# A change to a kernel

A Trainium2 kernel in raw Bass. Each change is traced through the code before it is run; then its result is given, and at the end why.

## The inputs

From the reference program:

~~~python
D_MODEL = 1024
BATCH = 1
SEQ = 256
DEPTH = 2
CHUNK = 64
PLE_DIM = 256
N_A = DEPTH // 2
N_B = DEPTH - N_A
POOL_WINDOWS = (2, 4, 8, 16)
N_POOL_GROUPS = len(POOL_WINDOWS)
POOL_GROUP_DIM = D_MODEL // N_POOL_GROUPS
POOL_WMAX = max(POOL_WINDOWS)
SB_HEADS = 16
SB_HEAD_DIM = D_MODEL // SB_HEADS
SB_SCALE = SB_HEAD_DIM ** -0.5
Q_BLOCK = 128
EPS = 1e-6
MLA_HEADS = 8
MLA_NOPE = 64
MLA_ROPE = 32
MLA_V = 64
MLA_QK = MLA_NOPE + MLA_ROPE
MLA_Q_RANK = 256
MLA_KV_RANK = 128
ROPE_THETA = 10000.0
MOBA_HEADS = 8
MOBA_HEAD_DIM = 64
MOBA_W = MOBA_HEADS * MOBA_HEAD_DIM
MOBA_BLOCK = 256
MOBA_TOPK = 3
MOBA_Q_CHUNK = 16
S5_GROUP = 16
S5_GROUPS = D_MODEL // S5_GROUP
S5_STATE = 64
S5_CHUNK = 128
DT_MIN = 1e-3
DT_MAX = 1e-1
D_FF = 4 * D_MODEL
N_EVEN = (DEPTH + 1) // 2
N_ODD = DEPTH // 2
IN_SIZES = [MLA_Q_RANK, MLA_KV_RANK, MLA_ROPE, MOBA_W, MOBA_W, MOBA_W]
IN_COLS = sum(IN_SIZES)
IN_SPLITS = [int(v) for v in np.cumsum(IN_SIZES)[:-1]]
def setup_inputs(seed=0):
    out = dict(first_inputs(seed))
    for name, value in second_inputs(seed + 1).items():
        if name != "x":
            out[name + "_2"] = value
    return out
def setup_inputs(seed=0):
    import zlib
    import numpy as np
    out = dict(_drawn_inputs(seed))
    spreads = {}
    factors = {'a_norm': 2.715,
     'a_scale': 3.822,
     'kv_norm': 5.144,
     'k_norm': 8.0,
     'b_norm': 5.034,
     'b_q_norm': 8.0,
     'mix_norm_g_2': 6.69,
     'g_cq_2': 8.0,
     'g_ckv_2': 8.0,
     'g_qn_mla_2': 8.0,
     'g_kn_mla_2': 8.0,
     'g_qn_moba_2': 8.0,
     'g_kn_moba_2': 8.0,
     'lam_re_2': 64.0,
     'lam_im_2': 34.816,
     'log_dt_2': 39.88,
     'b_re_2': 46.808,
     'b_im_2': 50.288,
     'c_re_2': 48.664,
     'c_im_2': 51.8,
     'ffn_norm_g_2': 8.0}
    for name, (base, spread) in spreads.items():
        noise = np.random.default_rng([zlib.crc32(name.encode()), seed]).standard_normal(out[name].shape)
        drawn = base * np.exp(spread * noise) if base else spread * noise
        out[name] = __import__('jax').numpy.asarray(drawn.astype(out[name].dtype))
    for name, factor in factors.items():
        out[name] = (out[name] * factor).astype(out[name].dtype)
    return out
~~~

## The kernel

This version passes the check below. Parts that the changes do not touch are left out, as marked.

~~~python
from contextlib import ExitStack
import concourse.bass as bass
from concourse import mybir
F32 = mybir.dt.float32
BF16 = mybir.dt.bfloat16
F32R = mybir.dt.float32r
ALU = mybir.AluOpType
ACT = mybir.ActivationFunctionType
AX_X = mybir.AxisListType.X
P = 128
S, D = 256, 1024
NT = S // P
# ... lines 13 to 20 left out
MH, MQK, MNOPE, MROPE = 8, 96, 64, 32
# ... lines 22 to 26 left out
FC = 8
NB = FC * 2 * 4 * GI
# ... lines 29 to 31 left out
FS = tuple(2 * QS[m % 4] + m // 4 for m in range(FC))
UG_BLOCKS = (0, 2, 1, 3)
AHEAD = 3
MOBA_TURNS = {4: ("qmoba", 0), 5: ("qmoba", 1), 6: ("kmoba", 0), 7: ("kmoba", 1)}
BIG = -1.0e30
LAG = 2
HID_BANKS = (2, 2)
# ... lines 39 to 45 stand in the diff
            "d_skip": 8, "g_cq": 2, "g_ckv": 1, "k_norm": 1, "q_norm": 1, "qn_mla": 1, "kn_mla": 1,
            "qn_moba": 1, "kn_moba": 1}
VEC_AT = {}
for _n, _k in VEC_ROWS.items():
    VEC_AT[_n] = sum(VEC_ROWS[m] for m in VEC_AT)
NVEC = sum(VEC_ROWS.values())
CONST_COLS = {"ident": 128, "tneg": 128, "skip_at": 128, "mask_st": 128, "mask_ts": 128, "cos": 32, "sin": 32,
# ... lines 53 to 58 left out
def constants():
# ... lines 60 to 64 left out
    put("ident", np.eye(P))
# ... lines 66 to 85 left out
class Units:
    def __init__(self):
        self.at, self.bank, self.before, self.by, self.count = {}, [], [], [], []
        self.last, self.turn, self.banks, self.high = {}, 0, list(range(8)), {}
    def add(self, name, freed_by, bank=None):
        if freed_by == "av":
            self.high[name] = len(self.high) + 1
            freed_by = "v"
        if bank is None:
            bank = self.banks[self.turn % len(self.banks)]
            self.turn += 1
        q = len(self.bank)
        assert name not in self.at, name
        self.at[name] = q
        self.bank.append(bank)
        self.before.append(self.last.get(bank))
        self.by.append(freed_by)
        self.count.append(self.by.count(freed_by))
        self.last[bank] = q
    def done(self, name):
        return self.at[name] + 1
    def emptied(self, name):
        return self.count[self.at[name]]
    def freed_in_order(self, names):
        counts = sorted(self.count[self.at[name]] for name in names)
        for name, count in zip(names, counts):
# ... lines 112 to 130 left out
def plan():
# ... lines 132 to 185 left out
    u.banks, u.turn = [4, 5, 6, 7], 0
    u.add(("rmap", 0), "v", bank=0)
    for b in range(5):
        if b < 4:
            u.add(("ug", b), "v", bank=4 + b)
        if b >= 2:
# ... lines 192 to 197 stand in the diff
            u.add(("state_out", n), "v" if n == 2 else "a", bank=n)
    for b in range(4):
        u.add(("state_outT", b), "a")
    u.banks, u.turn = list(range(8)), 0
    for h in range(2):
        gemm(u, ("val", h), 1, "v")
        if h:
            turned_in_two(u, ("ffn", 1), (0, 1))
# ... lines 206 to 268 left out
    def add(name, parts, reader):
        out.append((name, parts, reader))
# ... lines 271 to 311 left out
def program(nc, w, out):
# ... lines 313 to 331 left out
    with ExitStack() as ctx:
        def sb(name, shape, dt=F32):
            return ctx.enter_context(nc.sbuf_tensor(name, shape, dt))
        def sem(name):
            return ctx.enter_context(nc.semaphore(name))
        ps = [ctx.enter_context(nc.psum_tensor(f"bank{i}", [P, 512], F32)) for i in range(8)]
        x = sb("x", [P, NT, D])
        h = sb("h", [P, NT, D])
        sp_hi = nc.alloc_sbuf_tensor_at("sp_hi", [P, 4, 384], F32R, offset=nc.sbuf_base)
        sp_lo = nc.alloc_sbuf_tensor_at("sp_lo", [P, 4, 384], F32R, offset=nc.sbuf_base + 4 * KC * S)
        hT = sb("hT", [P, 2, KC, S], F32R)
        hT_hi, hT_lo = hT[:, 0], hT[:, 1]
        ple_rows = nc.alloc_sbuf_tensor_at("ple_rows", [P, 2, D], F32, offset=nc.sbuf_base)
        xg_at = nc.alloc_sbuf_tensor_at("xg_at", [P, 8 * S], F32, offset=nc.sbuf_base)
        hidT_hi = sb("hidT_hi", [P, 4, S], F32R)
        hidT_lo = sb("hidT_lo", [P, 4, S], F32R)
        work = sb("work", [P, 12288])
        aux = sb("aux", [P, 5504])
        ring = sb("ring", [P, RING, BLK])
        split_at = nc.sbuf_base
        whi = sb("whi", [P, PARTS, BLK // 2], F32R)
        wlo = sb("wlo", [P, PARTS, BLK // 2], F32R)
        spare = nc.alloc_sbuf_tensor_at("spare", [P, 2, PARTS, BLK // 2], F32, offset=split_at)
        sig = sb("sig", [P, 2, 512])
        pT = sb("pT", [P, 2, 2, S])
        tneg_r = nc.alloc_sbuf_tensor_at("tneg_r", [P, P], F32R, offset=nc.sbuf_base)
        vrows = sb("vrows", [NVEC, P])
        vcols = sb("vcols", [P, NVEC])
        cst = sb("cst", [P, NCONST])
        bf = sb("bf", [P, 3, P], BF16)
        allneg = sb("allneg", [P, P])
        inv = sb("inv", [P, 2, NT])
        half_neg = sb("half_neg", [P, 32])
        ssq = sb("ssq", [P, 6, NT])
        ms = sb("ms", [P, 6, NT])
        rstd = sb("rstd", [P, 6, NT])
        ssh = sb("ssh", [P, 32])
        msh = sb("msh", [P, 32])
        rsh = sb("rsh", [P, 32])
        lowss = sb("lowss", [P, 4])
        lowms = sb("lowms", [P, 4])
        lowr = sb("lowr", [P, 4])
        nmax = sb("nmax", [P, 2, MH, NT])
        den = sb("den", [P, 2, MH, NT])
        rden = sb("rden", [P, 2, MH, NT])
        pa = sb("pa", [P, 2 * GQ, L + 1])
# ... lines 378 to 383 stand in the diff
        fade8 = sb("fade8", [P, GQ])
        block_landed = [[sem(f"block_landed{i}{half}") for half in "ab"] for i in range(RING)]
        (pe_done, act_emptied, dve_emptied, tables_landed, p_landed, pools_landed, vecs_landed,
         masks_ready, gains_ready, x_updated, ssq_ready, ms_ready, rstd_ready, headms_ready, headr_ready,
         heads_normed, logs_ready, sp_ready, lowms_ready, lowr_ready, max_ready, f2_done, halves_ready,
         dt_ready, zr_ready, exp_ready, angle_ready, sin_ready, s5_landed, inputs_scaled,
         injects_made, readouts_made, zeros_ready, zeros_stored, x_chunked, rows_ready, skips_scaled, states_ready,
         regrouped, waves_turned, waves_ready, fades_ready, gelu_ready,
         act_step, dve_step, pool_step, out_stored) = (
            sem(n) for n in (
                "pe_done", "act_emptied", "dve_emptied", "tables_landed", "p_landed",
# ... lines 395 to 401 left out
        val_landed = [sem(f"val_landed{b}") for b in range(2)]
        toep_landed = [sem(f"toep_landed{s}") for s in range(4)]
        readout_stored, taps_stored = ([sem(f"{n}_stored{b}") for b in range(2)] for n in ("readout", "taps"))
        x_half_landed = [sem(f"x_half_landed{b}") for b in range(2)]
        piece_landed = [sem(f"piece_landed{kk}") for kk in range(4)]
        ident_landed, piece_high, piece_low = (sem(n) for n in ("ident_landed", "piece_high", "piece_low"))
        ple_landed, lam_landed = sem("ple_landed"), sem("lam_landed")
        high_made, low_made, high_turned, inv_ready, gelu_high, relu_ready, first_used, exps_ready = (
# ... lines 410 to 415 stand in the diff
        def half_of(g):
            name = split_names[g // 2]
            n = size[name] // 2
            return name, slice(n * (g % 2), n * (g % 2) + n), (slice(None), g % PARTS, slice(0, n))
        def raw_rows(g):
            name, cols, _ = half_of(g)
# ... lines 422 to 432 left out
        ident, tneg = const("ident"), const("tneg")
# ... lines 434 to 455 left out
        junk = xg_at[:, 0:1024]
# ... lines 457 to 464 left out
        prods = aux[:, 4864:5376].rearrange("p (n k c) -> p n k c", n=4, k=4)
        scaled = work[:, 4096:6144].rearrange("p (n f c) -> p n f c", n=4, f=FC)
        s5_gain = work[:, 10240:10752].rearrange("p (f c) -> p f c", f=FC)
        xch = aux[:, 1024:3072].rearrange("p (j n) -> p j n", j=L)
        xg = xg_at[:, :].rearrange("p (l i j) -> p l i j", l=16, j=L)
        ug = work[:, 2048:4096].rearrange("p (g c) -> p g c", g=G)
# ... lines 471 to 476 stand in the diff
        toep_slot = [(2 * order["val", 0] + part) % PARTS for part in range(2)]
        val_rows = work[:, 4096:8192].rearrange("p (b n) -> p b n", b=2)
        rmap = row_scales[:, 0:NC]
        rrow = row_scales[:, NC:2 * NC].rearrange("p (t c) -> p t c", t=NT)
        yc = work[:, 0:2048].rearrange("p (f j n) -> p f j n", f=2, j=L)
# ... lines 482 to 484 left out
        def _(sp):
            def toep_in(part, pairs=(0, 1)):
                if part == 0:
# ... lines 488 to 491 left out
                for b in range(2):
                    sp.wait_ge(taps_stored[b], 16 * (part + 1))
                for pair in pairs:
                    for s in range(4):
                        rows = bass.AP(tensor=w["scratch_taps"].tensor, ap=[[1024, GI], [64, L], [1, 512]],
                                       offset=((2 * part + pair) * P + 32 * s) * 1024 + 64)
                        if part or pair:
                            sp.wait_ge(toep_landed[s], 16 * (2 * part + pair))
                        sp.dma_start(spare[:, pair, toep_slot[part], 512 * s:512 * s + 512], rows)\
# ... lines 501 to 516 left out
            for n, (name, parts, _) in enumerate(blocks):
# ... lines 518 to 524 left out
                if name == ("readout", 1):
# ... lines 526 to 528 left out
                    for t in range(NT):
                        for nb in range(2):
                            sp.wait_ge(dve_emptied, u.emptied(("acc", 0, 2 * t + nb)))
# ... lines 532 to 563 left out
                if name[0] == "readout":
                    for b in range(2):
                        sp.wait_ge(readout_stored[b], 32 * (name[1] + 1))
                    for q, (at, src) in enumerate(parts):
# ... lines 568 to 572 left out
                        if name[1] and q == 1:
                            sp.wait_ge(pe_done, done(("inject", 3)))
# ... lines 575 to 587 left out
            for k, (t, c0, c1) in enumerate(OUT_PIECES):
                sp.wait_ge(dve_emptied, u.emptied(("acc", 1, k)))
# ... lines 590 to 592 left out
        def _(pe):
            def begin(name):
                before = u.before[u.at[name]]
                if before is not None and u.by[before] == "a":
                    pe.wait_ge(act_emptied, u.count[before])
                elif before is not None:
                    pe.wait_ge(dve_emptied, u.count[before])
                return bank(name)
            def emptied(name):
                if u.by[u.at[name]] == "a":
                    pe.wait_ge(act_emptied, u.emptied(name))
                else:
                    pe.wait_ge(dve_emptied, u.emptied(name))
# ... lines 606 to 672 left out
            pe.transpose(b[:, 0:NVEC], vrows[:, :], ident[0:NVEC, 0:NVEC]).then_inc(pe_done, 1)
# ... lines 674 to 745 left out
            def stick_logits(c):
                pair = [begin(("logits", 2 * c + odd)) for odd in range(2)]
# ... lines 748 to 837 left out
            def moba_scores(i):
                pair = [begin(("scores", i + odd)) for odd in range(2)]
# ... lines 840 to 1023 left out
            def tap_product(n):
                b = begin(("toep", n))
                part, half = n // 2, n % 2
                wt = [spare[:, pair, toep_slot[part], :].rearrange("p (s j m h o) -> p s j m h o", s=4, j=L, m=2, h=GH)
                      for pair in range(2)]
                for s in range(4):
                    for q in range(4):
                        rows = slice(32 * QS[q], 32 * QS[q] + 32)
                        last = pe.matmul(b[rows, s * P:(s + 1) * P].rearrange("p (j o) -> p j o", j=L),
                                         ug[:, GQ * half + 8 * QS[q] + 4 * part + s, :], wt[q // 2][:, s, :, q % 2, half, :],
                                         start=(s == 0), stop=False, skip_group_check=True)
                last.then_inc(pe_done, 1)
            def read_out(part, halves, quarters):
                wr = weights(("readout", part), 32, P)
                for s in range(4):
                    for r in range(2):
                        for half in halves:
                            rows = slice(GP * half, GP * half + GP)
                            for q in quarters:
                                to = slice(32 * QS[q], 32 * QS[q] + 32)
                                last = pe.matmul(bank(("state_out", 2 * part + half))[to, s * P:(s + 1) * P],
                                                 states[rows, 8 * (4 * part + q) + 4 * r + s, :], wr[rows, 8 * q + 4 * r + s, :],
                                                 start=False, stop=(r == 1), skip_group_check=True)
                            if s == 3 and r == 1 and q == 3:
                                last.then_inc(pe_done, 1)
            def state_turn(n):
                b = begin(("state_outT", n))
                half = n // 2
                for part in range(2):
                    emptied(("state_out", 2 * part + half))
# ... lines 1054 to 1061 stand in the diff
            for part in range(2):
                for s in range(4):
                    pe.wait_ge(toep_landed[s], 32 * (part + 1))
                for half in range(GH):
                    tap_product(2 * part + half)
# ... lines 1067 to 1077 stand in the diff
                    pe.wait_ge(states_ready, 3)
                    weights_here(("readout", 1))
                    read_out(1, (0, 1), (2, 3))
            for n in range(4):
                state_turn(n)
            for hh in range(2):
# ... lines 1084 to 1088 left out
        def _(act):
            steps_done = [0]
            def link(ins):
                steps_done[0] += 1
                ins.then_inc(act_step, 1)
                act.wait_ge(act_step, steps_done[0])
            def filled(name):
                act.wait_ge(pe_done, done(name))
                return bank(name)
            def copy_out(name, dst, src=None, scale=1.0, func=ACT.Copy):
                b = filled(name)
                act.activation(dst, b[:, :] if src is None else src, func, scale=scale).then_inc(act_emptied, 1)
            def turned_out(stage, pairs, units=(1, 3), width=P):
                for k in units:
                    b = filled(("T", stage, k))
                    for n, (dst, name, one) in enumerate(pairs):
                        if name is None:
                            ins = act.activation(dst[0:width, 2 * k:2 * k + 2, :].rearrange("p c s -> p (c s)"),
                                                 b[0:width, :], ACT.Copy)
                            continue
                        for cc in range(2):
                            c = 2 * k + cc
                            ins = act.activation(dst[0:width, c, :], b[0:width, cc * S:cc * S + S], ACT.Copy,
                                                 scale=gain(name, 0 if one else c, width))
                    ins.then_inc(act_emptied, 1)
            def turned_high(stage, name, units=range(4)):
                for k in units:
                    b = filled(("T", stage, k))
                    if name is None:
                        ins = act.activation(hT_hi[:, 2 * k:2 * k + 2, :].rearrange("p c s -> p (c s)"), b[:, :], ACT.Copy)
                    else:
                        for cc in range(2):
                            ins = act.activation(hT_hi[:, 2 * k + cc, :], b[:, cc * S:cc * S + S], ACT.Copy,
                                                 scale=gain(name, 2 * k + cc))
                    ins.then_inc(high_turned, 1)
            def fill(g):
# ... lines 1125 to 1138 left out
                if name[0] in gained:
                    for kk in range(4):
                        n = slice(512 * kk, 512 * kk + 512)
                        ins = act.activation(whi[at][:, n], ring[:, slot[name], cols][:, n], ACT.Copy,
                                             scale=gain(gained[name[0]], 4 * (g % 2) + kk))
                    ins.then_inc(high_made, 1)
# ... lines 1145 to 1166 left out
            act.wait_ge(dve_emptied, u.emptied("vec"))
# ... lines 1168 to 1350 left out
            def hidden_high(layer, n):
# ... lines 1352 to 1354 left out
                for k in range(2):
                    if HID_BANKS[layer] == 4:
                        act.wait_ge(hid_made, 2 * (FB * layer + n) + k + 1)
                    else:
                        act.wait_ge(dve_emptied, u.emptied((("f1", layer, n), 0, k)))
                    act.activation(to[:, 2 * k:2 * k + 2, :], hid[:, 2 * k:2 * k + 2, :], ACT.Copy).then_inc(hid_high, 1)
            def mlp(layer, m):
# ... lines 1362 to 1364 left out
                for i in range(FB + 1):
# ... lines 1366 to 1386 left out
                    if layer == 0 and i == 5:
                        act.preload_act_table_set("silu_and_others")
                        act.wait_ge(waves_turned, 1)
                        act.activation(waves[:, :, :], waves[:, :, :], ACT.Sin, scale=6.283185).then_inc(waves_ready, 1)
# ... lines 1391 to 1400 left out
            for t in range(NT):
                for nb in range(2):
                    act.wait_ge(dve_emptied, u.emptied(("acc", 0, 2 * t + nb)))
# ... lines 1404 to 1415 left out
            for n in (0, 1, 3):
# ... lines 1417 to 1419 left out
                part, half = n // 2, n % 2
# ... lines 1421 to 1459 left out
        def _(dve):
            steps_done = [0]
            def link(ins):
                steps_done[0] += 1
                ins.then_inc(dve_step, 1)
                dve.wait_ge(dve_step, steps_done[0])
            def filled(name):
                dve.wait_ge(pe_done, done(name))
                return bank(name)
            def emptied(name):
                dve.wait_ge(act_emptied, u.emptied(name))
            def turned_out(stage, pairs, units=(0, 2), width=P, chunks=8):
                for k in units:
                    b = filled(("T", stage, k))
                    for n, (dst, name, one) in enumerate(pairs):
                        if name is None:
                            ins = dve.tensor_copy(dst[0:width, 2 * k:2 * k + 2, :].rearrange("p c s -> p (c s)"),
                                                  b[0:width, :])
                            continue
                        for cc in range(min(2, chunks - 2 * k)):
                            c = 2 * k + cc
                            ins = dve.tensor_scalar(dst[0:width, c, :], b[0:width, cc * S:cc * S + S],
                                                    gain(name, 0 if one else c, width), None, ALU.mult)
                    ins.then_inc(dve_emptied, 1)
            def turned_low(stage, name, units=range(4)):
                for k in units:
                    b = bank(("T", stage, k))
                    dve.wait_ge(high_turned, u.high[("T", stage, k)])
                    for cc in range(2):
                        c = 2 * k + cc
                        ins = dve.scalar_tensor_tensor(out=hT_lo[:, c, :], in0=b[:, cc * S:cc * S + S],
                                                       scalar=1.0 if name is None else gain(name, c), in1=hT_hi[:, c, :],
                                                       op0=ALU.mult, op1=ALU.subtract)
                    ins.then_inc(dve_emptied, 1)
            def fill(g):
                name, cols, at = half_of(g)
                dve.wait_ge(high_made, g + 1)
                if name[0] in gained:
                    for kk in range(4):
                        n = slice(512 * kk, 512 * kk + 512)
                        ins = dve.scalar_tensor_tensor(out=wlo[at][:, n], in0=ring[:, slot[name], cols][:, n],
                                                       scalar=gain(gained[name[0]], 4 * (g % 2) + kk),
                                                       in1=whi[at][:, n], op0=ALU.mult, op1=ALU.subtract)
                    ins.then_inc(low_made, 1)
                    return
                dve.tensor_tensor(wlo[at], raw_rows(g), whi[at], ALU.subtract).then_inc(low_made, 1)
# ... lines 1506 to 1509 left out
            def refill_piece(name, half, kk):
# ... lines 1511 to 1514 left out
                ins = dve.tensor_tensor(wlo[at][:, n], raw_rows(g)[:, n], whi[at][:, n], ALU.subtract)
                if kk == 3:
                    ins.then_inc(low_made, 1)
# ... lines 1518 to 1524 left out
            def add_to_x(stage, nb_at, nb, t):
                b = filled((stage, nb, t))
                xs = x[:, t, nb_at * 512:(nb_at + 1) * 512]
                dve.tensor_tensor(xs, xs, b[:, :], ALU.add).then_inc(dve_emptied, 1)
            def s5_angles():
# ... lines 1530 to 1539 left out
                both, turns, o = lam[:, 10:12, :], lam[:, 12:14, :], lam[:, 6:8, :]
                link(dve.tensor_copy(lam[:, 11, :], lam[:, 4, :]))
                link(dve.tensor_scalar(turns, both, 1 / tau, magic, ALU.mult, ALU.add))
                link(dve.tensor_scalar(turns, turns, magic, None, ALU.subtract))
                link(dve.scalar_tensor_tensor(out=o, in0=turns, scalar=-c1, in1=both, op0=ALU.mult, op1=ALU.add))
# ... lines 1545 to 1550 left out
                link(dve.tensor_scalar(lam[:, 11, :], lam[:, 11, :], magic, None, ALU.subtract))
                link(dve.tensor_tensor(turn8[:, :], lam[:, 10, :], lam[:, 11, :], ALU.subtract))
            def waves_made(step):
                quarter, whole = (waves[:, n, :].rearrange("p (x c) -> p x c", c=NC) for n in range(2))
                if step == 0:
                    link(dve.tensor_tensor(whole, const("ramp").unsqueeze(1).broadcast_to([P, GQ, NC]),
                                           turn8[:, :].unsqueeze(2).broadcast_to([P, GQ, NC]), ALU.mult))
# ... lines 1558 to 1561 left out
                link(dve.tensor_scalar(fades, fades, 12582912.0, None, ALU.subtract))
                ins = dve.tensor_tensor(v, v, fades, ALU.subtract)
                if step == 1:
                    link(ins)
                else:
                    ins.then_inc(waves_turned, 1)
            def scaled_chunks(n):
                b = filled(("ug", n))
# ... lines 1570 to 1595 stand in the diff
                        one, two = (v[:, r, m].rearrange("p m (q c) -> p m q c", c=NC)[:, :, :, 0:NC - 1]
                                    for v in (spun, crossed))
                        to = states[:, 32 * pair:32 * pair + 32, :].rearrange("p (m r q) c -> p r m q c", m=4, r=2)[:, r, m, :, 1:NC]
                        ins = dve.tensor_tensor(to, one, two, op)
                    ins.then_inc(states_ready, 1)
                    dve.wait_ge(states_ready, (2 if m.start == 0 else 3) if pair else 1)
            def s5_powers():
# ... lines 1603 to 1627 left out
                link(dve.tensor_tensor(e2, e2, lam[:, 4, :], ALU.subtract))
                dve.tensor_tensor(lam[:, 6, :], c, b2, ALU.mult)
                dve.tensor_tensor(lam[:, 7, :], e2, b2, ALU.mult)
                for m in (1, 2, 4):
                    ar, ai = re[:, 0:m, :], im[:, 0:m, :]
                    br, bi = (v[:, m - 1:m, :].broadcast_to([P, m, GQ]) for v in (re, im))
                    for n, (p1, p2) in enumerate(((ar, br), (ai, bi), (ar, bi), (ai, br))):
                        ins = dve.tensor_tensor(prods[:, n, 0:m, :], p1, p2, ALU.mult)
                    link(ins)
                    dve.tensor_tensor(re[:, m:2 * m, :], prods[:, 0, 0:m, :], prods[:, 1, 0:m, :], ALU.subtract)
                    link(dve.tensor_tensor(im[:, m:2 * m, :], prods[:, 2, 0:m, :], prods[:, 3, 0:m, :], ALU.add))
            def s5_inputs():
# ... lines 1640 to 1648 left out
                both = bb[:, 0:NB].rearrange("p (f r q i) -> p f r q i", f=FC, r=2, q=4)
# ... lines 1650 to 1661 left out
                dve.tensor_tensor(halves[:, :, 0, :], scaled[:, 0], scaled[:, 1], ALU.subtract).then_inc(inputs_scaled, 1)
                dve.tensor_tensor(halves[:, :, 1, :], scaled[:, 2], scaled[:, 3], ALU.add).then_inc(inputs_scaled, 1)
            def s5_inject(f):
# ... lines 1665 to 1675 left out
                for r in range(2):
                    other = b[:, 4 - 4 * r:8 - 4 * r].unsqueeze(3).broadcast_to([P, 4, GI, L])
                    dve.tensor_tensor(at[:, 4 * r:4 * r + 4], ai[:, 4 * r:4 * r + 4], other, ALU.mult)
                link(dve.tensor_tensor(to, ar, b.unsqueeze(3).broadcast_to([P, 8, GI, L]), ALU.mult))
                dve.tensor_tensor(injects[f], injects[f], t2, ALU.add).then_inc(injects_made, 1)
            def s5_taps(f):
                for half in range(GH):
                    b = filled(("taps", f, half))
                    pair = f // 2
                    if pair >= 2:
                        dve.wait_ge(taps_stored[pair % 2], 16 * (pair // 2))
                    elif pair:
# ... lines 1688 to 1690 left out
                    to = taps[:, pair % 2, :].rearrange("p (k m h o) -> p k m h o", k=L, m=2, h=GH)[:, :, f % 2, half, :]
                    dve.scalar_tensor_tensor(out=to, in0=const("skip_at").rearrange("p (k o) -> p k o", k=L),
                                             scalar=s5_cols[:, 0, 2 * f + half:2 * f + half + 1],
                                             in1=b[:, 0:P].rearrange("p (k o) -> p k o", k=L),
                                             op0=ALU.mult, op1=ALU.add).then_inc(dve_emptied, 1)
            dve.memset(allneg[:, :], -1.0).then_inc(masks_ready, 1)
            b = filled("vec")
            dve.tensor_copy(vcols[:, :], b[:, 0:NVEC]).then_inc(dve_emptied, 1)
            dve.wait_ge(dve_emptied, 1)
            for half in range(2):
                for kk in range(4):
                    if kk < 2:
                        turned_low("a", "a_norm", (2 * half + kk,))
                    n = slice(512 * kk, 512 * kk + 512)
                    raw = ring[:, 0, 2048 * half + 512 * kk:2048 * half + 512 * kk + 512]
                    dve.wait_ge(high_made if kk == 3 else piece_high, half + 1 if kk == 3 else 3 * half + kk + 1)
                    dve.tensor_tensor(wlo[:, half, n], raw, whi[:, half, n], ALU.subtract)\
# ... lines 1708 to 1712 left out
            means(0)
            refills(("u", 0))
            s5_angles()
            refills(("u", 1))
            s5_powers()
            refills(("za", 0))
# ... lines 1719 to 1724 stand in the diff
            dve.tensor_copy(tneg_r[:, :], tneg).then_inc(masks_ready, 1)
            for nb in range(2):
                for t in range(NT):
                    b = filled(("mixed", nb, t))
                    emptied(("za", nb, t))
                    dve.tensor_tensor(h[:, t, nb * 512:(nb + 1) * 512], b[:, :], z_tok[:, t, nb * 512:(nb + 1) * 512],
                                      ALU.mult).then_inc(dve_emptied, 1)
# ... lines 1732 to 1738 left out
            def gate_in(name, t, nb, other, free):
# ... lines 1740 to 1743 left out
                ins = dve.tensor_tensor(s, s, other, ALU.mult)
                if free:
                    ins.then_inc(dve_emptied, 1)
                    dve.wait_ge(dve_emptied, u.emptied(free))
                else:
                    link(ins)
# ... lines 1750 to 1780 left out
            def half_scale(tokens, nb):
                qh, _, n = half_heads(tokens, nb)
                dve.wait_ge(headr_ready, headnorms[0])
                dve.tensor_tensor(qh, qh, rsh[:, n].rearrange("p (t h) -> p t h", t=NT).unsqueeze(3)
                                  .broadcast_to([P, NT, NH // 2, HD]), ALU.mult).then_inc(heads_normed, 1)
# ... lines 1786 to 1813 left out
            for j in range(NH // 2 + LAG + 1):
                for n in ((0,), (1, 2), ())[min(j, 2)]:
                    nb, t = divmod(n, NT)
                    b = filled(("ple1", nb, t))
                    dve.tensor_copy(pl_tok[1][:, t, 512 * nb:512 * nb + 512], b[:, :]).then_inc(dve_emptied, 1)
# ... lines 1819 to 1830 left out
                for i in (2 * j, 2 * j + 1):
                    if i < NH:
                        dve.wait_ge(sp_high, i + 1)
                        dve.tensor_tensor(sp_lo[:, i % 4, :], sps[:, i % 4, :], sp_hi[:, i % 4, :],
                                          ALU.subtract).then_inc(sp_low, 1)
                if j > LAG + 1 and (j - LAG) % 2 == 0:
# ... lines 1837 to 1839 left out
                    dve.tensor_tensor(hv, b[:, :].rearrange("p (n t d) -> p n t d", n=4, t=NT), zv, ALU.mult)\
                        .then_inc(dve_emptied, 1)
# ... lines 1842 to 1874 left out
            def rotate(a1, a2, out1, out2, n, spread):
                cs, sn = (const(name).rearrange("p (t c) -> p t c", t=NT) for name in ("cos", "sin"))
                part = [ropes[:, k, :, 0:n, :] for k in range(4)]
                if n > 1:
                    cs, sn = (a.unsqueeze(2).broadcast_to([P, NT, n, 16]) for a in (cs, sn))
                else:
                    part = [a[:, :, 0, :] for a in part]
                for o, a, c in zip(part, (a1, a2, a1, a2), (cs, sn, sn, cs)):
                    ins = dve.tensor_tensor(o, a, c, ALU.mult)
                link(ins)
                if spread:
                    part = [a.unsqueeze(2).broadcast_to([P, NT, MH, 16]) for a in part]
# ... lines 1887 to 1907 left out
            def row_scale(name, count):
                buf, n, width = rows_of(name)
                dve.wait_ge(headr_ready, count)
# ... lines 1911 to 1935 left out
            def soft_out(m):
# ... lines 1937 to 1941 left out
                dve.tensor_tensor(h[:, :, 256 * m:256 * m + 256].rearrange("p t (n d) -> p n t d", d=HD),
                                  b[:, :].rearrange("p (n t d) -> p n t d", n=4, t=NT),
                                  rd.unsqueeze(3).broadcast_to([P, 4, NT, HD]), ALU.mult).then_inc(dve_emptied, 1)
            for i in range(2 * MH + AHEAD + 1):
# ... lines 1946 to 1949 left out
                if i >= AHEAD and i - AHEAD < 2 * MH:
                    b = filled(("probsT", i - AHEAD))
                    dve.tensor_copy(probsT[:, (i - AHEAD) % 3, :], b[:, 0:384]).then_inc(dve_emptied, 1)
# ... lines 1953 to 1968 left out
            def hidden_low(layer, n):
                high, low = hid_parts(n)
                for k in range(2):
                    c = slice(2 * k, 2 * k + 2)
                    dve.wait_ge(hid_high, 2 * (FB * layer + n) + k + 1)
                    dve.tensor_tensor(low[:, c, :], hid[:, c, :], high[:, c, :], ALU.subtract).then_inc(hid_low, 1)
            def squared(layer, i):
                before = FB * HID_BANKS[0] * layer + HID_BANKS[layer] * i
                for n in range(HID_BANKS[layer]):
                    b = bank((("f1", layer, i), 0, n))
                    dve.wait_ge(relu_ready, before + n + 1)
                    if HID_BANKS[layer] == 2:
                        pair = hid[:, 2 * n:2 * n + 2, :].rearrange("p c s -> p (c s)")
                        dve.tensor_tensor(pair, b[:, :], pair, ALU.mult).then_inc(dve_emptied, 1)
                        continue
                    dve.tensor_tensor(hid[:, n, :], b[:, 0:S], hid[:, n, :], ALU.add).then_inc(dve_emptied, 1)
                    if n >= 2:
                        k = n - 2
                        pair = hid[:, 2 * k:2 * k + 2, :]
                        dve.wait_ge(dve_emptied, u.emptied((("f1", layer, i), 0, 2 * k + 1)))
                        dve.scalar_tensor_tensor(out=pair, in0=pair, scalar=0.0, in1=pair, op0=ALU.max, op1=ALU.mult)\
                            .then_inc(hid_made, 1)
            def mlp(layer, m):
# ... lines 1992 to 2019 left out
                for k, (t, c0, c1) in enumerate(OUT_PIECES):
                    b = filled(("acc", layer, k))
                    xs = x[:, t, c0:c1]
                    dve.scalar_tensor_tensor(out=xs, in0=b[:, :], scalar=inv[:, layer, t:t + 1],
                                             in1=xs, op0=ALU.mult, op1=ALU.add).then_inc(dve_emptied, 1)
# ... lines 2025 to 2039 left out
            b = filled(("rmap", 0))
            dve.tensor_copy(rmap, b[:, 0:NC]).then_inc(dve_emptied, 1)
            dve.wait_ge(dve_emptied, u.emptied(("rmap", 0)))
            for n in range(3):
                scaled_chunks(n)
            dve.wait_ge(waves_ready, 1)
            dve.wait_ge(fades_ready, 2)
            dve.wait_ge(regrouped_by_act, 2)
# ... lines 2048 to 2055 stand in the diff
                            b[:, :].rearrange("p (g j o) -> p j g o", g=4, j=L)).then_inc(dve_emptied, 1)
            dve.wait_ge(first_gelus, 1)
            link(dve.tensor_copy(hT_hi[:, 0, :], ybuf[:, 0, :]))
            dve.tensor_tensor(hT_lo[:, 0, :], ybuf[:, 0, :], hT_hi[:, 0, :], ALU.subtract).then_inc(gelu_ready, 1)
            for n in range(4):
                if n == 2:
                    refill(("f2", 0, FB - 1), 0)
                c = slice(2 * n if n else 1, 2 * n + 2)
                dve.wait_ge(gelu_high, n + 1)
                dve.tensor_tensor(hT_lo[:, c, :], ybuf[:, c, :], hT_hi[:, c, :], ALU.subtract).then_inc(gelu_ready, 1)
# ... lines 2066 to 2077 left out
        def _(pool):
# ... lines 2079 to 2092 left out
            for k in range(4):
                n = slice(16 * (k % 2), 16 * (k % 2) + 16)
# ... lines 2095 to 2106 left out
            for pair in range(FC // 2):
                pool.dma_start(w["scratch_taps"][pair, :, 0:512], taps[:, 1, :]).then_inc(zeros_stored, 16)
            def store_taps(pair):
                pool.wait_ge(dve_emptied, u.emptied(("taps", 2 * pair + 1, 1)))
                pool.dma_start(w["scratch_taps"][pair, :, 512:1024], taps[:, pair % 2, :]).then_inc(taps_stored[pair % 2], 16)
            for f in range(FC):
                if f == 6:
                    pool.wait_ge(exp_ready, 2)
                    pool.wait_ge(waves_turned, 1)
                    pool.tensor_copy(fades, fade8[:, :].unsqueeze(2).broadcast_to([P, GQ, NC])).then_inc(fades_ready, 1)
# ... lines 2117 to 2130 left out
                pool.tensor_tensor(to, ar, c.unsqueeze(2).broadcast_to([P, 8, L + 1, GI]), ALU.mult).then_inc(pool_step, 1)
# ... lines 2132 to 2135 left out
                pool.tensor_tensor(to, to, at, ALU.subtract).then_inc(readouts_made, 1)
# ... lines 2137 to 2144 left out
def s5_layouts(inputs):
    import numpy as np
    def both(re, im):
# ... lines 2148 to 2193 left out
~~~

## The check

Each version is built for the chip and then run in the instruction-level simulator with its race detector on. The run must end, and the outputs must be finite and agree with the reference within bounds. A version can fail by a data race, a semaphore race, a deadlock, NaN or inf, wrong values, a read of memory that it has not written, or a refusal by the build. The simulator fills memory that was never written with NaN and refuses most reads of bytes that still belong to an earlier tile.

## Change 1, to the kernel above

~~~diff
--- before.py
+++ after.py
@@ -39,7 +39,7 @@
 LATE_TURN = 1
 REACH = 144
 WARM, HOLD = 9, 5
-KEEP = (0, 3, 12, 5)
+KEEP = (0, 3, 5, 0)
 SPLIT = ("u", "za", "a_out", "gate0", "k", "v", "q", "zb", "b_out", "gate1", "wc", "wq", "wk", "wv", "w_o",
          "val", "gate", "f1", "f2")
 VEC_ROWS = {"a_norm": 8, "a_scale": 8, "kv_norm": 8, "b_norm": 8, "mix0": 8, "ffn0": 8, "mix1": 8, "ffn1": 8,
@@ -192,6 +192,9 @@
             u.add(("inject", b - 2), "v", bank=2 + b)
     u.add(("inject", 3), "v", bank=7)
     for part in range(2):
+        if part:
+            for r in range(2):
+                u.add(("driven", r), "v", bank=4 + r)
         for n in (2 * part, 2 * part + 1):
             u.add(("toep", n), "", bank=n)
         for n in (2 * part, 2 * part + 1):
@@ -378,6 +381,7 @@
         pb = sb("pb", [P, 2 * GQ, L + 1])
         bb = sb("bb", [P, NB + GI])
         cs = sb("cs", [P, NB])
+        negated = sb("negated", [P, P])
         row_scales = sb("row_scales", [P, 2 * NC])
         s5_cols = sb("s5_cols", [P, 2, 2 * FC])
         turn8 = sb("turn8", [P, GQ])
@@ -410,6 +414,7 @@
             sem(n) for n in ("high_made", "low_made", "high_turned", "inv_ready", "gelu_high", "relu_ready",
                              "first_used", "exps_ready"))
         regrouped_by_act, first_gelus = sem("regrouped_by_act"), sem("first_gelus")
+        second_spun = sem("second_spun")
         sp_high, sp_low = sem("sp_high"), sem("sp_low")
         hid_made, hid_high, hid_low = sem("hid_made"), sem("hid_high"), sem("hid_low")
         gained = {"k": "kv_norm", "v": "kv_norm", "q": "b_norm", "zb": "b_norm"}
@@ -471,6 +476,8 @@
         states = aux[:, 0:2048].rearrange("p (x c) -> p x c", c=NC)
         spun, crossed, driven = (aux[:, 2240 + 1024 * n:3264 + 1024 * n].rearrange("p (r m c) -> p r m c", r=2, m=4)
                                  for n in range(3))
+        spins = ((spun, crossed), tuple(xg_at[:, 1024 * n:1024 * n + 1024].rearrange("p (r m c) -> p r m c", r=2, m=4)
+                                        for n in range(2)))
         faded = pT[:, :, :, :].rearrange("p l k s -> p (l k s)").rearrange("p (r m c) -> p r m c", r=2, m=4)
         waves = h
         fades = sig[:, :, :].rearrange("p b (x c) -> p (b x) c", c=NC)
@@ -1054,8 +1061,8 @@
                 for jj in range(4):
                     last = pe.transpose(b[:, jj * P:(jj + 1) * P], yc[:, half, 4 * (n % 2) + jj, :], ident)
                 last.then_inc(pe_done, 1)
-            def keep_busy(count):
-                emptied(("inject", 1))
+            def keep_busy(count, done_driven=False):
+                emptied(("driven" if done_driven else "inject", 1))
                 for _ in range(count):
                     pe.matmul(bank(("inject", 0))[:, :], hT_hi[:, 0, 0:P], hT_hi[:, 0:2, :].rearrange("p c s -> p (c s)"),
                               start=True, stop=True, skip_group_check=True)
@@ -1067,11 +1074,18 @@
                 if part == 0:
                     weights_here(("readout", 0))
                     keep_busy(KEEP[2])
+                    pe.wait_ge(second_spun, 1)
+                    for r in range(2):
+                        b = begin(("driven", r))
+                        for n in range(2):
+                            last = pe.matmul(b[:, :], negated[:, :] if r and n else ident,
+                                             spins[1][n][:, r].rearrange("p m c -> p (m c)"), start=(n == 0), stop=(n == 1))
+                        last.then_inc(pe_done, 1)
                     pe.wait_ge(states_ready, 1)
                     for half in range(GH):
                         read_out(0, (half,), range(4))
                 else:
-                    keep_busy(KEEP[3])
+                    keep_busy(KEEP[3], True)
                     pe.wait_ge(states_ready, 2)
                     weights_here(("readout", 1), first=True)
                     read_out(1, (0, 1), (0, 1))
@@ -1570,26 +1584,33 @@
                 to = ug.rearrange("p (q l) c -> p l q c", q=4)[:, 4 * UG_BLOCKS[n]:4 * UG_BLOCKS[n] + 4]
                 dve.tensor_tensor(to, b[:, :].rearrange("p (l q c) -> p l q c", l=4, q=4),
                                   rmap.unsqueeze(1).unsqueeze(1).broadcast_to([P, 4, 4, NC]), ALU.mult)                    .then_inc(dve_emptied, 1)
-            def spin_pair(pair):
-                cosines, sines = (waves[:, k, 512 * pair:512 * pair + 512].rearrange("p (m c) -> p m c", m=4) for k in range(2))
-                both = [v.unsqueeze(1).broadcast_to([P, 2, 4, 128]) for v in (cosines, sines)]
+            def rotations(pair):
+                return [waves[:, k, 512 * pair:512 * pair + 512].rearrange("p (m c) -> p m c", m=4).unsqueeze(1)
+                        .broadcast_to([P, 2, 4, 128]) for k in range(2)]
+            def spin_back(pair):
+                both, (spun, crossed) = rotations(pair), spins[pair]
                 for odd in range(2):
-                    name = ("inject", 2 * pair + odd)
-                    b = filled(name)[:, :].rearrange("p (m r c) -> p r m c", m=2, r=2)
+                    b = filled(("inject", 2 * pair + odd))[:, :].rearrange("p (m r c) -> p r m c", m=2, r=2)
                     m = slice(2 * odd, 2 * odd + 2)
                     dve.tensor_tensor(spun[:, :, m], b, both[0][:, :, m], ALU.mult)
-                    dve.tensor_tensor(crossed[:, :, m], b[:, ::-1], both[1][:, :, m], ALU.mult).then_inc(dve_emptied, 1)
+                    ins = dve.tensor_tensor(crossed[:, :, m], b[:, ::-1], both[1][:, :, m], ALU.mult)
+                    ins.then_inc(dve_emptied, 1)
                     if pair == odd == 0:
                         scaled_chunks(3)
                 dve.wait_ge(dve_emptied, u.emptied(("inject", 2 * pair + 1)))
-                dve.tensor_tensor(driven[:, 0], spun[:, 0], crossed[:, 0], ALU.add)
-                link(dve.tensor_tensor(driven[:, 1], spun[:, 1], crossed[:, 1], ALU.subtract))
+            def scan(pair, driven):
                 fade = fades[:, 16 * pair:16 * pair + 16, :].rearrange("p x c -> p (x c)")
                 for r in range(2):
-                    ins = dve.tensor_tensor_scan(faded[:, r].rearrange("p m c -> p (m c)"), fade,
-                                                 driven[:, r].rearrange("p m c -> p (m c)"), 0.0, ALU.mult, ALU.add)
-                link(ins)
-                for m in (slice(0, 2), slice(2, 4)) if pair else (slice(0, 4),):
+                    ins = dve.tensor_tensor_scan(faded[:, r].rearrange("p m c -> p (m c)"), fade, driven(r), 0.0, ALU.mult, ALU.add)
+                    if pair:
+                        ins.then_inc(dve_emptied, 1)
+                if pair:
+                    dve.wait_ge(dve_emptied, u.emptied(("driven", 1)))
+                else:
+                    link(ins)
+            def spin_on(pair, pieces):
+                both, (spun, crossed) = rotations(pair), spins[pair]
+                for m in pieces:
                     dve.tensor_tensor(spun[:, :, m], faded[:, :, m], both[0][:, :, m], ALU.mult)
                     link(dve.tensor_tensor(crossed[:, :, m], faded[:, ::-1, m], both[1][:, :, m], ALU.mult))
                     for r, op in enumerate((ALU.subtract, ALU.add)):
@@ -1719,6 +1740,7 @@
             s5_inputs()
             refill(("za", 1), 0)
             dve.wait_ge(tables_landed, 16)
+            dve.tensor_scalar(negated[:, :], ident, -1.0, None, ALU.mult)
             dve.tensor_copy(bf[:, 0, :], ident).then_inc(masks_ready, 1)
             dve.tensor_copy(bf[:, 1, :], const("mask_st")).then_inc(masks_ready, 1)
             dve.tensor_copy(bf[:, 2, :], const("mask_ts")).then_inc(masks_ready, 1)
@@ -2048,8 +2070,15 @@
             for b in range(2):
                 dve.wait_ge(taps_stored[b], 32)
             dve.memset(states[:, :, 0:1], 0.0)
-            for pair in range(2):
-                spin_pair(pair)
+            spin_back(0)
+            dve.tensor_tensor(driven[:, 0], spun[:, 0], crossed[:, 0], ALU.add)
+            link(dve.tensor_tensor(driven[:, 1], spun[:, 1], crossed[:, 1], ALU.subtract))
+            scan(0, lambda r: driven[:, r].rearrange("p m c -> p (m c)"))
+            spin_back(1)
+            dve.sem_inc(second_spun, 1)
+            spin_on(0, (slice(0, 4),))
+            scan(1, lambda r: filled(("driven", r))[:, :])
+            spin_on(1, (slice(0, 2), slice(2, 4)))
             refill(("f2", 0, FB - 2), 1)
             b = filled(("state_out", 2))
             dve.tensor_copy(yc[:, 0, :, 64:128].rearrange("p j (g o) -> p j g o", g=4),
~~~

### Trace

1. Hunks in order.
 - `KEEP` changes from `(0, 3, 12, 5)` to `(0, 3, 5, 0)`: filler matmul counts.
 - `plan()`: units `("driven", 0)` and `("driven", 1)`, freed by "v", banks 4 and 5, added at the head of part 1.
 - New SBUF tensor `negated` [P, P], 512 bytes per partition.
 - New semaphore `second_spun`.
 - `spins`: pair 0 keeps `spun, crossed` in `aux`; pair 1 gets `xg_at[:, 0:1024]` and `xg_at[:, 1024:2048]`.
 - `keep_busy` may wait on `("driven", 1)` instead of `("inject", 1)`.
 - PE, part 0: wait on `second_spun`, four matmuls into `driven`, two `pe_done` increments, then the old wait and `read_out(0, ...)`.
 - DVE: `spin_pair` is split into `spin_back`, `scan` and `spin_on`, reordered across the pairs.
 - DVE: `negated` is written beside the `bf` copies.

2. `KEEP` and `keep_busy`. KEEP[2] = 5 filler matmuls go into bank 4, `bank(("inject", 0))`, after the wait on `("inject", 1)`. KEEP[3] = 0 leaves only the wait on `("driven", 1)`. Does the filler spoil bank 4 for `driven` 0? Both are PE writes, and the Trainium skill's TensorE page says matmuls start and complete in program order; `start=(n == 0)` then overwrites. That closes it.

3. `negated`. It is written by `dve.tensor_scalar(negated[:, :], ident, -1.0, None, ALU.mult)` behind `dve.wait_ge(tables_landed, 16)`, the wait that also stands before the copy into `bf[:, 0, :]` from the same `ident`. PE reads it only after `second_spun`. That increment follows a DVE wait on increments of much later DVE instructions on the same FIFO queue, so the write has finished. The operands are SBUF F32 [128, 128], legal as stationary operands. Arithmetic: r = 0 gives spun + crossed; r = 1, n = 1 uses `negated` and gives spun − crossed. These match the two DVE lines kept for pair 0.

4. Do the `xg_at` bytes still hold live data when `spin_back(1)` writes them? `xg` feeds the `ug` products. The first write follows `filled(("inject", 2))`. The plan gives ug 0, ug 1, ug 2, inject 0, ug 3, inject 1, inject 2, inject 3, so `pe_done` at inject 2 lies beyond ug 3 and all `xg` reads. `hidT_hi` and `hidT_lo` share the space, but layer 1 writes them only after later `f1` units. The spans 0:1024 and 1024:2048 fill the 2048 columns exactly. Uses of `junk` are in omitted lines.

5. `dve.sem_inc(second_spun, 1)`: is it early? `spin_back(1)` ends with `dve.wait_ge(dve_emptied, u.emptied(("inject", 3)))`. The increment attached to the last `crossed` product fires on its completion, and the `spun` products precede it in the FIFO. The standalone increment therefore comes after the data, and step 5 holds.

6. DVE counts. The "v" units in plan order are rmap, ug 0, ug 1, ug 2, inject 0, ug 3, inject 1, inject 2, inject 3, driven 0, driven 1, state_out 2. DVE issues rmap, chunks 0 to 2, inject 0, chunk 3, inject 1, inject 2, inject 3, then `scan(1)` twice, then state_out 2. The order agrees. Pair 0's scan output in `faded` is read by `spin_on(0)` before `scan(1)` overwrites it, in DVE order with `link` and the states wait between.

7. `pe_done` counts. `done(name)` is `self.at[name] + 1`, so PE must increment in plan order. Let N be the count after toep 1. The printed loop adds, for part 0, toep 0, toep 1, state_out 0, state_out 1; for part 1, driven 0, driven 1, toep 2, toep 3, state_out 2, state_out 3. Hence done(state_out 0) = N+1, done(state_out 1) = N+2, done(driven 0) = N+3, done(driven 1) = N+4, done(toep 2) = N+5.

8. What does PE do? In `if part == 0:` it fills `driven` first. `last.then_inc(pe_done, 1)` for r = 0 makes N+1 and for r = 1 makes N+2. Only then come `pe.wait_ge(states_ready, 1)` and `read_out(0, (half,), range(4))`, whose increment at `s == 3 and r == 1 and q == 3` makes N+3 for half 0 and N+4 for half 1. The two pairs are swapped. From toep 2 at N+5 the counts agree again.

9. Does the swap deadlock? DVE's `filled(("driven", 0))` waits for N+3, which needs `read_out` of half 0, which needs `states_ready` 1. `spin_on(0, ...)` provides that before `scan(1)`. DVE is merely late, and reads banks 4 and 5 after they were written. No cycle appears there. In part 1, PE waits for driven 1 to be emptied, which DVE reaches after N+4.

10. Does the swap hurt a reader of state_out? ACT drains units 0, 1 and 3 in `for n in (0, 1, 3):`, and the plan marks 0 and 1 as freed by "a". ACT's helper is `act.wait_ge(pe_done, done(name))`. For state_out 0 that is N+1, now reached when driven 0 finishes. At that moment PE has not issued `read_out(0, ...)`: it still needs driven 1 and `states_ready` 1. So ACT may read bank 0 holding only the tap product while PE later accumulates into bank 0 from `states`. State_out 1 is the same at N+2 with bank 1.

11. Could another wait order them? ACT's lines 1417 to 1419, at the head of that loop, are omitted, so the exact call is unseen. Any wait through `done(("state_out", 0))` gives N+1, and no printed ACT line waits on `states_ready`. On the PE side nothing before `read_out` waits for ACT; `emptied(("state_out", ...))` comes only in `state_turn`. The ACT read and the PE writes of bank 0 are unordered. The PSUM page of the Trainium skill calls for a semaphore guard by bank × quadrant, since a PE write and a ScalarE read together collide.

12. Remaining: all `pe_done` increments come from PE alone, in order, so this is not a race of increments. The new matmuls write 512 F32 columns, one bank, and `scan` reads a single PSUM tensor beside SBUF `fade`. SBUF grows by 512 bytes; the full total cannot be formed.

13. Weighing: the arithmetic, overlay and DVE counts hold. The `pe_done` numbering does not, and it releases ACT onto banks 0 and 1 before their read-out. An early copy would also lose the state term and give wrong values, but the unordered access is met first by the race detector. The forecast is a data race between ACT's read of state_out 0 and PE's accumulation into bank 0.

Verdict before the run: it fails with a data race (chance of passing: 4 in 100).

### Result

The version failed with a data race.

~~~text
PsumBankConflict: PSUM bank conflict (core 0): PE WRITE(bank0) and the earlier Activation READ(bank0) both use PSUM bank 0, partitions 0-31, and nothing orders them: the earlier instruction is Activation instruction #445 and engine PE is only synchronized with Activation instructions through #444.
Prior Instruction I-7099 : ACT Activation wait:S[pe_done]>=273 out=[dt.float32@work_set:[[12288, 128], [128, 8], [1, 64]]] in=[dt.float32@bank0_set:[[512, 128], [16, 8], [128, 4], [1, 16]], 0, 1, 0] func=ActivationFunctionType.Copy  update:S[act_emptied]++1
Current Instruction I-4490 :  PE Matmult wait:S[states_ready]>=1 out=[dt.float32@bank0_set:[[512, 32], [1, 128]]] in=[dt.float32@ring_set:[[8192, 64], [1, 128]], dt.float32@aux_set:[[5504, 64], [1, 32]]] start_tensor_calc=False stop_tensor_calc=False tile_size=(64, 32) tile_position=(0, 0) 
~~~

## Trying a fix

Steps 7, 8 and 10 found this fault. `pe_done>=273` on the ACT Copy is N+1, so N is 272 and `driven` 0 meets it. The PE matmul behind `states_ready>=1` is `read_out(0, ...)` writing bank 0. The `plan()` hunk must place both `driven` units before `state_out` 0.

~~~diff
--- before.py
+++ after.py
@@ -193,9 +193,9 @@
     u.add(("inject", 3), "v", bank=7)
     for part in range(2):
-        if part:
+        for n in (2 * part, 2 * part + 1):
+            u.add(("toep", n), "", bank=n)
+        if part == 0:
             for r in range(2):
                 u.add(("driven", r), "v", bank=4 + r)
-        for n in (2 * part, 2 * part + 1):
-            u.add(("toep", n), "", bank=n)
         for n in (2 * part, 2 * part + 1):
             u.add(("state_out", n), "v" if n == 2 else "a", bank=n)
~~~

The plan then reads toep 0, toep 1, driven 0, driven 1, state_out 0, state_out 1, as PE issues them, so ACT's wait for state_out 0 becomes N+3. The "v" and "a" counts, the earlier users of banks 4 and 5 and every number from toep 2 on stay the same. No space is added. The remaining risk is a hidden fault in left-out uses of the `xg_at` bytes, which seems small. Chance of passing: 90 in 100.

The patched version passed the check.

The run confirms that the new plan order clears the conflict; the patched version was not run on a chip. The patch cures the fault: it renumbers the units as PE issues them and adds no wait, and it gives up no part of the change. Moving the `driven` matmuls behind `read_out(0, ...)` would also match the failing plan, but would hold them behind `states_ready` 1. The run does not prove any hunk alone.

## Why change 1 failed

`Units.done` returns `self.at[name] + 1`, so a wait on `pe_done` identifies a unit only if PE increments in plan order. That rule comes from the code.

Before the change, PE issued toep 0, toep 1 and then the read-out, with no unit between. The count for state_out 0 could only be reached by its own last matmul, which stands behind `states_ready` 1.

A chip would be harmed too (not run): ACT can read bank 0 before the state term is added, and the Trainium skill's PSUM page says a TensorE write and a ScalarE read at once in one bank and quadrant collide and can return wrong data.

The trace in hindsight. Steps 7, 8 and 10 decided it: the plan order, the issue order, and ACT's wait released at N+1.

Step 11 says "nothing before `read_out` waits for ACT". That is too broad: the printed `begin` can wait on `act_emptied`, and the message shows PE synchronized with ACT through #444. What is missing is any order with #445. The repair supplies it by making ACT's count wait for the read-out, not by a PE wait for #445.

Step 11 had to leave ACT's exact call open, because it stands in omitted lines; the wait printed in the message settles it. Step 4 left the `junk` uses in omitted lines and leaned on an unseen order for layer 1's hidden buffers. The patched version keeps the same `xg_at` writes, and the run found no fault there.

To carry over. When a change adds or moves units in a plan whose semaphore counts come from position in the list, or moves the work that increments the semaphore, compare the order of the plan's adds with the order in which the engine issues its increments, and follow every waiter whose count now names another unit.
